# A change to a kernel

A Trainium2 kernel in Tile for eight cores. Each change is traced through the code before it is run; then its result is given, and at the end why.

## The inputs

From the reference program:

~~~python
D_MODEL = 2048
BATCH = 1
SEQ = 512
DEPTH = 1
GRID_W = 64
R_HEADS = 16
R_HEAD_DIM = 64
R_WIDTH = R_HEADS * R_HEAD_DIM
DECAY_LORA = 64
ICLR_LORA = 64
A_Q_HEADS = 16
A_KV_HEADS = 4
A_HEAD_DIM = 64
A_GROUP = A_Q_HEADS // A_KV_HEADS
A_WIDTH = A_Q_HEADS * A_HEAD_DIM
A_KV_WIDTH = A_KV_HEADS * A_HEAD_DIM
AXIS_DIM = A_HEAD_DIM // 2
Q_BLOCK = 128
ROPE_THETA = 10000.0
N_BRANCHES = 2
NORM_EPS = 1e-6
GN_EPS = 64e-5
SHIFT_SIZES = (R_WIDTH, R_WIDTH, R_WIDTH, 2 * DECAY_LORA, 2 * ICLR_LORA)
SHIFT_WIDTH = 3 * R_WIDTH + 2 * DECAY_LORA + 2 * ICLR_LORA
REST_SIZES = (R_WIDTH, A_WIDTH, A_KV_WIDTH, A_KV_WIDTH, A_WIDTH, N_BRANCHES * D_MODEL)
D_IN = SHIFT_WIDTH + 2 * R_WIDTH // 2 * 1 + 2 * A_WIDTH + 2 * A_KV_WIDTH + N_BRANCHES * D_MODEL - R_WIDTH + R_WIDTH // 1 * 0
kernel_name = "hybrid_rwkv7_axial_gqa_gated_block"
_first_inputs = setup_float32
_narrow_inputs = setup_float32
~~~

## The kernel

This version passes the check below. Parts that the changes do not touch are left out, as marked.

~~~python
from contextlib import ExitStack
import numpy as np
import ml_dtypes
import concourse.bass as bass
import concourse.tile as tile
from concourse import mybir
from concourse.masks import make_identity
BF = mybir.dt.bfloat16
F32 = mybir.dt.float32
ACT = mybir.ActivationFunctionType
ALU = mybir.AluOpType
AX = mybir.AxisListType
ALL = ("core_a", "core_b", "hbm")
GROUPS = [list(range(8))]
T, D, KT = 512, 2048, 16
NC4 = 12
KDEC = float(np.exp(-0.5))
def input_shard_spec():
    return {
        "w0": (None, None, ALL),
        "w_up": (None, None, None, ALL),
        "a0": (None, None, ALL),
# ... lines 23 to 32 left out
    }
def _constants():
    p = np.arange(128)
    ident = np.eye(128)
    blockones = (p[:, None] // 64 == p[None, :] // 64).astype(np.float64)
# ... lines 38 to 50 left out
        before = (q[:, None] < f[None, :]) if d == 0 else (q[:, None] > f[None, :])
        upto = before | (q[:, None] == f[None, :])
        after = (q[:, None] > f[None, :]) if d == 0 else (q[:, None] < f[None, :])
        masks += [-1.0 * before, 1.0 * upto, -1.0 * after]
    eye = (q[:, None] == f[None, :]).astype(np.float64)
# ... lines 56 to 59 left out
    pair = q // 2
    cs = np.concatenate([np.cos(ang)[:, pair].T, np.sin(ang)[:, pair].T], axis=1)
    return cb.astype(ml_dtypes.bfloat16), cs.astype(np.float32)
def kernel(tc, ins, outs):
    nc = tc.nc
    V, A, G, PE, SP = nc.vector, nc.scalar, nc.gpsimd, nc.tensor, nc.sync
    x, w_in, out = ins["x"], ins["w_in"], outs[0]
    pid = nc.partition_id()
    cb_np, cs_np = _constants()
    cb_d = nc.inline_tensor(cb_np, name="cbt")
    cs_d = nc.inline_tensor(cs_np, name="cst")
    stack = ExitStack()
    with stack:
        sb = stack.enter_context(tc.sbuf_pool(name="sb", bufs=1))
        mmp = stack.enter_context(tc.psum_pool(name="mm", bufs=2))
        axp = stack.enter_context(tc.psum_pool(name="aux", bufs=4))
        atp = stack.enter_context(tc.psum_pool(name="atp", bufs=2))
        def S(shape, name, dt=BF, tag=None, bufs=None):
            if tag is None:
                return sb.tile(shape, dt, name=name)
            return sb.tile(shape, dt, name=name, tag=tag, bufs=bufs)
        def aux(shape, dt=F32):
            return axp.tile(shape, dt, name="aux", tag="aux")
        def att(shape, dt=F32):
            return atp.tile(shape, dt, name="att", tag="att")
        A.preload_act_table_set("natural_log_exp_and_others")
        xt = [S([128, D], f"x{i}", tag="c4", bufs=NC4) for i in range(4)]
        prow_g = S([16, 128], "prow_g")
        prow = S([21, 128], "prow")
        mu = ins["shift_mu"]
        ident0 = S([128, 128], "ident0")
        make_identity(nc, ident0[:])
        with tc.manual_schedule(engines={mybir.EngineType.SP}):
            for i in range(4):
                SP.dma_start(out=xt[i][:], in_=x[0, i * 128:(i + 1) * 128, :])
                if i == 0:
                    SP.dma_start(out=prow_g[:], in_=ins["norm_g"][0, :].rearrange("(a p) -> a p", p=128))
        for i in range(2):
            m3 = mu[0, i, 0:3072].rearrange("(j r c) -> j r c", j=3, r=8)
            G.dma_start(out=prow[3 * i:3 * i + 3, :], in_=m3[:, bass.ds(pid, 1), :].rearrange("j r c -> j (r c)"))
            G.dma_start(out=prow[6 + 2 * i:8 + 2 * i, :], in_=mu[0, i, 3072:3328].rearrange("(j c) -> j c", j=2))
        G.dma_start(out=prow[10:12, :], in_=ins["w0"][0])
        G.dma_start(out=prow[12:14, :], in_=ins["a0"][0])
        for i, nm in enumerate(["k_k", "k_a", "r_k", "gn_w", "gn_b"]):
            G.dma_start(out=prow[14 + i:15 + i, :], in_=ins[nm][0:1, :])
        for j, nm in enumerate(["q_norm_g", "k_norm_g"]):
            for e in range(2):
                G.dma_start(out=prow[19 + j:20 + j, 64 * e:64 * e + 64], in_=ins[nm][0:1, :])
        junk = S([128, 1024], "junk", tag="c4", bufs=NC4)
        junk2 = S([128, 1024], "junk2", tag="c4", bufs=NC4)
        def loadw(name, parts, eng=SP):
            n = sum(c for _, c in parts)
            t = S([128, KT, n], name, tag="c4", bufs=NC4)
            o = 0
            for col, c in parts:
                eng.dma_start(out=t[:, :, o:o + c],
                              in_=w_in[0, :, bass.ds(col, c)].rearrange("(k p) c -> p k c", p=128))
                o += c
            return t
        def load2(name, rows, nk=KT):
            ts = []
            for i in range(nk // 8):
                t = S([128, 8, 256], f"{name}{i}", tag="c4", bufs=NC4)
                SP.dma_start(out=t[:], in_=rows[i * 1024:(i + 1) * 1024].rearrange("(k p) c -> p k c", p=128))
                ts.append(t)
            return ts
        w_lora = load2("w_lora", w_in[0, :, 3072:3328])
        w_k = loadw("w_k", [(pid * 128 + 1024, 128)])
        upw = S([128, 2, 128], "upw")
        SP.dma_start(out=upw[:, 0, :], in_=ins["w_up"][0].rearrange("d r c -> (d r) c"))
        SP.dma_start(out=upw[:, 1, :], in_=ins["a_up"][0].rearrange("d r c -> (d r) c"))
        w_r = loadw("w_r", [(pid * 128, 128)])
        cb = S([128, cb_np.shape[1]], "cb")
        SP.dma_start(out=cb[:], in_=cb_d[:, :])
        ident, blockones, center, perm = (cb[:, i * 128:(i + 1) * 128] for i in range(4))
# ... lines 135 to 138 left out
        eye = cb[:, m0 + 384: m0 + 448]
        w_v = loadw("w_v", [(pid * 128 + 2048, 128)])
        w_q = loadw("w_q", [(pid * 128 + 4352, 128)])
        kvh = pid // 2
        w_kv = loadw("w_kv", [(kvh * 64 + 5376, 64), (kvh * 64 + 5632, 64)])
        cs = S([128, 2 * T], "cs", F32, tag="PTc", bufs=1)
        SP.dma_start(out=cs[:], in_=cs_d[:, :])
        cosT, sinT = cs[:, 0:T], cs[:, T:2 * T]
        epsx = S([128, 1], "epsx", F32)
        V.memset(epsx[:], 1e-6)
        epsgn = S([128, 1], "epsgn", F32)
        V.memset(epsgn[:], 64e-5)
        ln220 = S([128, 1], "ln220", F32)
        V.memset(ln220[:], float(10.0 * np.log(2.0)))
        gT = S([128, 16], "gT", F32)
        pg = aux([128, 16], BF)
        PE.transpose(pg[:], prow_g[:], ident0[0:16, 0:16])
        V.tensor_copy(gT[:], pg[:])
        PADC = 2
        hT = S([128, KT, T + 2 * PADC], "hT", tag="hT", bufs=1)
        G.memset(hT[:, :, 0:PADC], 0.0)
        G.memset(hT[:, :, T + PADC:], 0.0)
        ssx = S([128, 4, 2], "ssx", F32)
        rsx = S([128, 4], "rsx", F32)
        for i in range(4):
            A.activation(junk[:], xt[i][:, 0:1024], ACT.Square, accum_out=ssx[:, i, 0:1])
            V.scalar_tensor_tensor(junk2[:], xt[i][:, 1024:2048], 1.0, xt[i][:, 1024:2048], ALU.mult, ALU.mult, accum_out=ssx[:, i, 1:2])
            V.tensor_tensor(rsx[:, i:i + 1], ssx[:, i, 0:1], ssx[:, i, 1:2], ALU.add)
            A.activation(rsx[:, i:i + 1], rsx[:, i:i + 1], ACT.Ln, scale=1.0 / D, bias=epsx[:])
            A.activation(rsx[:, i:i + 1], rsx[:, i:i + 1], ACT.Exp, scale=-0.5)
            V.tensor_scalar(xt[i][:], xt[i][:], rsx[:, i:i + 1], None, ALU.mult)
            lo = PADC + i * 128
            for g in range(2):
                pt = aux([128, 8, 128], BF)
                for k8 in range(8):
                    k = g * 8 + k8
                    PE.transpose(pt[:, k8, :], xt[i][:, k * 128:(k + 1) * 128], ident0[:])
                if g == 0:
                    V.tensor_tensor(hT[:, 0:8, lo:lo + 128], pt[:],
                                    gT[:, 0:8].unsqueeze(2).to_broadcast([128, 8, 128]), ALU.mult)
                else:
                    for k8 in range(8):
                        k = g * 8 + k8
                        A.activation(hT[:, k, lo:lo + 128], pt[:, k8, :], ACT.Copy, scale=gT[:, k:k + 1])
        def proj(ps, w, lo, n, c0_=0, cn=128):
            for k in range(KT):
                PE.matmul(ps, w[:, k, c0_:c0_ + cn] if not isinstance(w, list) else w[k // 8][:, k % 8, c0_:c0_ + cn], hT[:, k, PADC + lo:PADC + lo + n], start=(k == 0), stop=(k == KT - 1))
        def mmt():
            return mmp.tile([128, T], F32, name="mm", tag="mm")
        par = S([128, 21], "par", F32)
        pp = att([128, 22], BF)
        PE.transpose(pp[:, 0:21], prow[:], ident0[0:21, 0:21])
        V.tensor_copy(par[:], pp[:, 0:21])
        def pc(i):
            return par[:, i:i + 1]
        c0 = S([128, 5], "c0", F32)
        V.tensor_tensor(c0[:, 0:3], par[:, 0:3], par[:, 3:6], ALU.add)
        V.tensor_tensor(c0[:, 3:5], par[:, 6:8], par[:, 8:10], ALU.add)
        V.tensor_scalar(c0[:], c0[:], -1.0, 1.0, ALU.mult, ALU.add)
        half = S([128, 6], "half", F32)
        V.tensor_scalar(half[:, 0:4], par[:, 10:14], 0.5, None, ALU.mult)
        V.tensor_scalar(half[:, 4:5], pc(15), 0.5, None, ALU.mult)
        V.tensor_scalar(half[:, 5:6], pc(15), -0.5, 1.0, ALU.mult, ALU.add)
        qg8 = S([128, 1], "qg8", F32)
        V.tensor_scalar(qg8[:], pc(19), 0.125, None, ALU.mult)
        rkb = S([128, 128], "rkb")
        V.tensor_scalar(rkb[:], blockones, pc(16), None, ALU.mult)
        ps_l = aux([128, 2, 66])
        for j in range(2):
            for k in range(KT):
                PE.matmul(ps_l[:, j, :], w_lora[k // 8][:, k % 8, 128 * j:128 * j + 128], hT[:, k, bass.ds(pid * 64 + (PADC - 1), 66)],
                          start=(k == 0), stop=(k == KT - 1))
        lsh = S([128, 2, 64], "lsh", F32)
        lown = S([128, 2, 64], "lown")
        lps = S([128, 2, 66], "lps", F32)
        V.tensor_copy(lps[:], ps_l[:])
        for j in range(2):
            V.tensor_scalar(lsh[:, j, :], lps[:, j, 1:65], c0[:, 3 + j:4 + j], None, ALU.mult)
            V.scalar_tensor_tensor(lsh[:, j, :], lps[:, j, 0:64], pc(6 + j), lsh[:, j, :], ALU.mult, ALU.add)
            V.scalar_tensor_tensor(lsh[:, j, :], lps[:, j, 2:66], pc(8 + j), lsh[:, j, :], ALU.mult, ALU.add)
        A.activation(lown[:, 0, :], lsh[:, 0, :], ACT.Tanh)
        V.tensor_copy(lown[:, 1, :], lsh[:, 1, :])
        lall = S([128, 8, 128], "lall")
        oa_all = S([128, 8, T], "oa_all")
        PAT = "R p f -> S p R f"
        with tc.collective(replica_groups=GROUPS, shared_outs=[lall[:], oa_all[:]], sems=2) as cc1:
            cc1.remote_dma_broadcast_einops(lall[:], lown[:].rearrange("p j t -> p (j t)"), remote_sem=cc1.sems[0], repeat=PAT)
            cc1.wait_inc(cc1.sems[0], 16, acquire=[lall[:]])
        sh = [S([128, T], f"sh{j}", F32, tag="f2", bufs=9) for j in range(3)]
        shb = [S([128, T], f"shb{j}") for j in range(3)]
        for j, w in ((1, w_k), (0, w_r), (2, w_v)):
            ps = mmt()
            proj(ps[:], w, 0, T)
            A.activation(sh[j][:], ps[:], ACT.Copy, scale=c0[:, j:j + 1])
            V.scalar_tensor_tensor(sh[j][:, 1:T], ps[:, 0:T - 1], pc(j), sh[j][:, 1:T], ALU.mult, ALU.add)
            V.scalar_tensor_tensor(shb[j][:, 0:T - 1], ps[:, 1:T], pc(3 + j), sh[j][:, 0:T - 1], ALU.mult, ALU.add)
            V.tensor_copy(shb[j][:, T - 1:T], sh[j][:, T - 1:T])
        rb, kb, vb = shb
        ksqr = S([128, T], "ksqr", tag="b1", bufs=8)
        A.activation(ksqr[:], kb[:], ACT.Square, scale=pc(14))
        inv = [S([128, T], f"inv{i}", F32, tag="f2", bufs=9) for i in range(3)]
        pkk = aux([128, T])
        PE.matmul(pkk[:], blockones, ksqr[:], start=True, stop=True)
        V.tensor_scalar(inv[0][:], pkk[:], 1e-24, None, ALU.max)
        w_zr = loadw("w_zr", [(pid * 128 + 3328, 128)])
        w_za = loadw("w_za", [(pid * 128 + 5888, 128)])
        w_ga = load2("w_ga", w_in[0, :, bass.ds(pid * 256 + 8960, 256)])
        w_gr = load2("w_gr", w_in[0, :, bass.ds(pid * 256 + 6912, 256)])
        (wb_a,) = load2("wb_a", ins["w_branch_attn"][0], 8)
        (wb_r,) = load2("wb_r", ins["w_branch_rwkv"][0], 8)
        w_o = load2("w_o", ins["w_out"][0])
        xo = S([128, 4, 256], "xo")
        SP.dma_start(out=xo[:], in_=x[0, :, bass.ds(pid * 256, 256)].rearrange("(i p) c -> p i c", p=128))
        gf = S([128, 256], "gf")
        SP.dma_start(out=gf[:], in_=ins["final_norm_g"][:].unsqueeze(0).to_broadcast([128, 256]))
        smask = [S([128, T], f"smask{d}") for d in range(2)]
        for d in range(2):
            G.memset(smask[d][:], 1.0)
            edge = 0 if d == 0 else 63
            G.memset(smask[d][:].rearrange("p (n t) -> p n t", t=64)[:, :, edge:edge + 1], 0.0)
        ar, bt, kt_, E1, keff, lws, thas = [], [], [], [], [], [], []
        v3 = lambda t: t[:].rearrange("p (n t) -> p n t", t=64)
        for d in range(2):
            rows = slice(64 * d, 64 * d + 64)
            pw = aux([128, T])
            PE.matmul(pw[:].rearrange("p (r t) -> p r t", r=8), upw[rows, 0, :], lall[rows, :, 0:64], start=True, stop=True)
            lw = S([128, T], f"lw{d}", F32, tag="f2", bufs=9)
            A.activation(lw[:], pw[:], ACT.Tanh, scale=0.5, bias=half[:, d:d + 1])
            lws.append(lw)
        for d in range(2):
            rows = slice(64 * d, 64 * d + 64)
            pa = aux([128, T])
            PE.matmul(pa[:].rearrange("p (r t) -> p r t", r=8), upw[rows, 1, :], lall[rows, :, 64:128], start=True, stop=True)
            tha = S([128, T], f"tha{d}", tag="b1", bufs=8)
            last_tanh = A.activation(tha[:], pa[:], ACT.Tanh, scale=0.5, bias=half[:, 2 + d:3 + d])
            thas.append(tha)
        A.preload_act_table_set("natural_log_exp_and_others")
        A.activation(inv[0][:], inv[0][:], ACT.Ln, scale=float(2.0 ** 20))
        A.activation(inv[0][:], inv[0][:], ACT.Exp, scale=-0.5, bias=ln220[:])
        kkn = S([128, T], "kkn")
        V.scalar_tensor_tensor(kkn[:], kb[:], pc(14), inv[0][:], ALU.mult, ALU.mult)
        for d in range(2):
            lw, tha = lws[d], thas[d]
            V.tensor_scalar(lw[:], lw[:], -0.5 * KDEC, -0.5 * KDEC, ALU.mult, ALU.add)
            cum = S([128, T], f"cum{d}", F32, tag="f2", bufs=9)
            if d == 0:
                V.tensor_tensor_scan(cum[:], smask[0][:], lw[:], 0.0, ALU.mult, ALU.add)
            else:
                V.tensor_tensor_scan(cum[:, ::-1], smask[1][:, ::-1], lw[:, ::-1], 0.0, ALU.mult, ALU.add)
            e1 = S([128, 8, 65], f"e1{d}")
            o = 1 if d == 0 else 0
            G.memset(e1[:, :, 64 * d:64 * d + 1], 1.0)
            A.activation(e1[:, :, o:o + 64], v3(cum), ACT.Exp)
            e2 = S([128, T], f"e2{d}", tag="b1", bufs=8)
            A.activation(e2[:], cum[:], ACT.Exp, scale=-1.0)
            inc, exc = e1[:, :, o:o + 64], e1[:, :, 1 - o:65 - o]
            ar_d = S([128, 2, 8, 64], f"ar{d}")
            sg = S([128, T], f"sg{d}", tag="b1", bufs=8)
            V.tensor_scalar(sg[:], tha[:], 0.5, 0.5, ALU.mult, ALU.add)
            bt_d = S([128, T], f"bt{d}")
            V.tensor_tensor(sg[:], sg[:], kkn[:], ALU.mult)
            V.tensor_tensor(bt_d[:], sg[:], e2[:], ALU.mult)
            V.tensor_tensor(ar_d[:, 0], v3(kkn), exc, ALU.mult)
            V.tensor_tensor(ar_d[:, 1], v3(rb), inc, ALU.mult)
            ke = S([128, T], f"ke{d}")
            G.tensor_scalar(ke[:], tha[:], half[:, 4:5], half[:, 5:6], ALU.mult, ALU.add)
            G.tensor_tensor(ke[:], ke[:], kb[:], ALU.mult)
            kt_d = S([128, T], f"kt{d}")
            (V if d == 0 else G).tensor_tensor(kt_d[:], ke[:], e2[:], ALU.mult)
            ar.append(ar_d); bt.append(bt_d); kt_.append(kt_d); E1.append(e1); keff.append(ke)
        kes = S([128, T], "kes", tag="b1", bufs=8)
        G.tensor_tensor(kes[:], keff[0][:], keff[1][:], ALU.add)
        G.tensor_tensor(kes[:], kes[:], rb[:], ALU.mult)
        pcf = aux([128, T])
        PE.matmul(pcf[:], rkb[:], kes[:], start=True, stop=True)
        cvb = S([128, T], "cvb", F32)
        V.tensor_tensor(cvb[:], pcf[:], vb[:], ALU.mult)
        V.tensor_scalar(cvb[:], cvb[:], pc(18), None, ALU.add)
        vt = S([128, 4, 128], "vt")
        RH = [S([128, 2, 4, 2, 64], f"RH{d}") for d in range(2)]
        btt = [S([128, 4, 128], f"btt{d}") for d in range(2)]
        ktt = [S([128, 4, 128], f"ktt{d}") for d in range(2)]
        def tr4(srcs):
            p_ = aux([128, 4, 128], BF)
            for b in range(4):
                PE.transpose(p_[:, b, :], srcs(b), ident)
            return p_
        p_ = tr4(lambda b: vb[:, b * 128:(b + 1) * 128])
        A.copy(vt[:], p_[:])
        O_loc = S([128, 8, 64], "oloc", F32)
        Rp = [S([128, 8, 64], f"Rp{d}") for d in range(2)]
        PTm = [S([128, 8, 64], f"PTm{d}") for d in range(2)]
        Qh = [S([128, 8, 64], f"Qh{d}", F32) for d in range(2)]
        units = [(h, b, cp) for b in range(4) for cp in range(2) for h in range(2)]
        dunits = [(h, b, cp) for h in range(2) for b in range(4) for cp in range(2)]
        AM, KM, NM, XT = [], [], [], []
# ... lines 335 to 369 left out
        cur = []
# ... lines 371 to 375 left out
        for j in range(5):
            for d in range(2):
                Pc, PTc, Xc = cur[d]
                pP = aux([128, 2, 4, 64])
                for h, b, cp in dunits:
                    PE.matmul(pP[hs(cp), h, b, :], PTc[hs(cp), h, b, :], Pc[hs(cp), h, b, :], start=True, stop=True)
                Pn = S([128, 2, 4, 64], f"P{d}_{j}", tag=f"P{d}", bufs=2)
                A.copy(Pn[:], pP[:])
                PTn = None
                if j < 4:
                    pPT = aux([128, 2, 4, 64])
                    for h, b, cp in dunits:
                        PE.matmul(pPT[hs(cp), h, b, :], Pc[hs(cp), h, b, :], PTc[hs(cp), h, b, :], start=True, stop=True)
                    PTn_t = S([128, 2, 4, 64], f"PT{d}_{j}", tag=f"PT{d}", bufs=2)
                    (A.copy if d == 0 else V.tensor_copy)(PTn_t[:], pPT[:])
                    PTn = PTn_t[:]
                pX = aux([128, 2, 4, 64])
                for h, b, cp in dunits:
                    PE.matmul(pX[hs(cp), h, b, :], Pn[hs(cp), h, b, :], Xc[hs(cp), h, b, :], start=True, stop=True)
                Xn = S([128, 2, 4, 64], f"X{d}_{j + 1}", tag=f"X{d}", bufs=2)
                V.tensor_tensor(Xn[:], pX[:], Xc[:], ALU.add)
                cur[d] = (Pn[:], PTn, Xn)
        for d in range(2):
            pZ = aux([128, 2, 4, 64])
            for h, b, cp in dunits:
                PE.matmul(pZ[hs(cp), h, b, :], KM[d][hs(cp), h, b, 0, :], vt[hs(cp), b, hs(h)], start=True, stop=True)
            A.copy(RH[d][:, :, :, 1, :], pZ[:])
        Sst = [S([128, 8, 64], f"Sst{d}") for d in range(2)]
        for d in range(2):
            XTd = cur[d][2]
            WU = S([128, 2, 4, 2, 64], f"WU{d}")
            for h in range(2):
                pW = aux([128, 4, 2, 64])
                for b in range(4):
                    for cp in range(2):
                        PE.matmul(pW[hs(cp), b, :, :], XTd[hs(cp), h, b, :], RH[d][hs(cp), h, b, :, :], start=True, stop=True)
                if h == 0:
                    A.copy(WU[:, h], pW[:])
                else:
                    V.tensor_copy(WU[:, h], pW[:])
            pRP = [aux([128, 2, 4, 64]) for _ in range(2)]
            for b in range(4):
                for h in range(2):
                    for cp in range(2):
                        PE.matmul(pRP[cp][hs(h), 0, b, :], WU[hs(cp), h, b, 0, :], AM[d][hs(cp), h, b, 1, :], start=True, stop=True)
                        PE.matmul(pRP[cp][hs(h), 1, b, :], WU[hs(cp), h, b, 0, :], btt[d][hs(cp), b, hs(h)], start=True, stop=True)
            ar_v = ar[d][:, 1].rearrange("p (b c) t -> p b c t", c=2)
            Rp_v = Rp[d][:].rearrange("p (b c) t -> p b c t", c=2)
            PT_v = PTm[d][:].rearrange("p (b c) t -> p b c t", c=2)
            Qh_v = Qh[d][:].rearrange("p (b c) t -> p b c t", c=2)
            Ol_v = O_loc[:].rearrange("p (b c) t -> p b c t", c=2)
            dcol = 64 if d == 0 else 0
            Dc = E1[d][:, :, dcol:dcol + 1].rearrange("p (b c) o -> p b c o", c=2)
            for cp in range(2):
                V.tensor_tensor(PT_v[:, :, cp, :], eye.unsqueeze(1).to_broadcast([128, 4, 64]), pRP[cp][:, 1], ALU.subtract)
                V.tensor_tensor(Rp_v[:, :, cp, :], ar_v[:, :, cp, :], pRP[cp][:, 0], ALU.subtract)
            pQO = [aux([128, 2, 4, 64]) for _ in range(2)]
            for b in range(4):
                for h in range(2):
                    for cp in range(2):
                        U0 = WU[hs(cp), h, b, 1, :]
                        vv = vt[hs(cp), b, hs(h)]
                        PE.matmul(pQO[cp][hs(h), 0, b, :], btt[d][hs(cp), b, hs(h)], U0, start=True, stop=False)
                        PE.matmul(pQO[cp][hs(h), 0, b, :], ktt[d][hs(cp), b, hs(h)], vv, start=False, stop=True)
                        PE.matmul(pQO[cp][hs(h), 1, b, :], U0, AM[d][hs(cp), h, b, 1, :], start=True, stop=False)
                        PE.matmul(pQO[cp][hs(h), 1, b, :], vv, KM[d][hs(cp), h, b, 1, :], start=False, stop=True)
            for cp in range(2):
                V.tensor_tensor(Qh_v[:, :, cp, :], pQO[cp][:, 0], Dc[:, :, cp, :].to_broadcast([128, 4, 64]), ALU.mult)
                if d == 0:
                    A.copy(Ol_v[:, :, cp, :], pQO[cp][:, 1])
                else:
                    V.tensor_tensor(Ol_v[:, :, cp, :], pQO[cp][:, 1], Ol_v[:, :, cp, :], ALU.add)
            order = list(range(8)) if d == 0 else list(range(7, -1, -1))
            V.tensor_copy(Sst[d][:, order[1], :], Qh[d][:, order[0], :])
            for i in range(1, 7):
                n, nx = order[i], order[i + 1]
                pS = aux([128, 64])
                for h in range(2):
                    PE.matmul(pS[hs(h), :], PTm[d][hs(h), n, :], Sst[d][hs(h), n, :], start=True, stop=True)
                V.scalar_tensor_tensor(Sst[d][:, nx, :], pS[:], E1[d][:, n, dcol:dcol + 1], Qh[d][:, n, :], ALU.mult, ALU.add)
        ps_q = mmt()
        proj(ps_q[:], w_q, 0, T)
        qg = S([128, T], "qg", tag="b1", bufs=8)
        qsq = S([128, T], "qsq", tag="b1", bufs=8)
        A.activation(qsq[:], ps_q[:], ACT.Square)
        A.activation(qg[:], ps_q[:], ACT.Copy, scale=qg8[:])
        ps_kv = mmt()
        proj(ps_kv[:], w_kv, 0, T)
        kg = S([64, T], "kg", tag="b1", bufs=8)
        ksq = S([64, T], "ksq", tag="b1", bufs=8)
        va = S([128, T], "va")
        A.activation(ksq[:], ps_kv[0:64, :], ACT.Square)
        A.activation(kg[:], ps_kv[0:64, :], ACT.Copy, scale=par[0:64, 20:21])
        V.tensor_copy(va[64:128, :], ps_kv[64:128, :])
        for i, (lhs, sq) in ((1, (blockones, qsq)), (2, (ones64, ksq))):
            p_ = att([128, T])
            PE.matmul(p_[:], lhs, sq[:], start=True, stop=True)
            if i == 1:
                A.preload_act_table_set("natural_log_exp_and_others")
            A.activation(inv[i][:], p_[:], ACT.Ln, scale=1.0 / 64, bias=epsx[:])
            A.activation(inv[i][:], inv[i][:], ACT.Exp, scale=-0.5)
        rot = []
        for i, (lhs1, lhs2, src, nm) in enumerate(((None, perm, qg, "q"), (dup, dperm, kg, "k"))):
# ... lines 479 to 499 left out
        PT = S([128, 2, 4, T], "PT", tag="PTc", bufs=1)
        for qt in range(4):
            for e in range(2):
# ... lines 503 to 505 left out
                nm = sb.tile([128, 1], F32, name=f"nm{qt}{e}")
                V.tensor_reduce(nm[:], psc[:], AX.X, ALU.max, negate=True)
                pe_ = S([128, T], f"pe{qt}{e}", tag="pe", bufs=3)
                sm = sb.tile([128, 1], F32, name=f"sm{qt}{e}")
# ... lines 510 to 574 left out
        cc2 = stack.enter_context(cc2_cm)
        def gather2(i, dst, src):
            cc2.remote_dma_broadcast_einops(dst, src, remote_sem=cc2.sems[i], repeat=PAT)
            cc2.wait_inc(cc2.sems[i], 16, acquire=[dst])
        gather2(0, or_all[:], orr[:])
        for i in range(4):
# ... lines 581 to 616 left out
~~~

## The check

Each version is built for the chip and then run in the instruction-level simulator with its race detector on. The run must end, and the outputs must be finite and agree with the reference within bounds. A version can fail by a data race, a semaphore race, a deadlock, NaN or inf, wrong values, a read of memory that it has not written, or a refusal by the build. The simulator fills memory that was never written with NaN and refuses most reads of bytes that still belong to an earlier tile. Tile gives a tile its slot at its first write; tiles of one tag take their slots in the order in which the code first writes them, while other ready work may be reordered; a deadlock over slots is found when the kernel is built.

## Change 1, to the kernel above

~~~diff
--- before.py
+++ after.py
@@ -89,24 +89,31 @@
         mu = ins["shift_mu"]
         ident0 = S([128, 128], "ident0")
         make_identity(nc, ident0[:])
-        with tc.manual_schedule(engines={mybir.EngineType.SP}):
-            for i in range(4):
-                SP.dma_start(out=xt[i][:], in_=x[0, i * 128:(i + 1) * 128, :])
-                if i == 0:
-                    SP.dma_start(out=prow_g[:], in_=ins["norm_g"][0, :].rearrange("(a p) -> a p", p=128))
-        for i in range(2):
+        ET = mybir.EngineType
+        phase1 = ExitStack()
+        phase1.enter_context(tc.manual_schedule(engines={ET.SP, ET.PE, ET.Activation, ET.DVE}))
+        def ldx(i):
+            SP.dma_start(out=xt[i][:], in_=x[0, i * 128:(i + 1) * 128, :])
+        def ldmu(i):
             m3 = mu[0, i, 0:3072].rearrange("(j r c) -> j r c", j=3, r=8)
-            G.dma_start(out=prow[3 * i:3 * i + 3, :], in_=m3[:, bass.ds(pid, 1), :].rearrange("j r c -> j (r c)"))
-            G.dma_start(out=prow[6 + 2 * i:8 + 2 * i, :], in_=mu[0, i, 3072:3328].rearrange("(j c) -> j c", j=2))
-        G.dma_start(out=prow[10:12, :], in_=ins["w0"][0])
-        G.dma_start(out=prow[12:14, :], in_=ins["a0"][0])
+            SP.dma_start(out=prow[3 * i:3 * i + 3, :], in_=m3[:, bass.ds(pid, 1), :].rearrange("j r c -> j (r c)"))
+            SP.dma_start(out=prow[6 + 2 * i:8 + 2 * i, :], in_=mu[0, i, 3072:3328].rearrange("(j c) -> j c", j=2))
+        ldx(0)
+        SP.dma_start(out=prow_g[:], in_=ins["norm_g"][0, :].rearrange("(a p) -> a p", p=128))
+        ldx(1)
+        ldmu(0)
+        ldx(2)
+        ldmu(1)
+        ldx(3)
+        SP.dma_start(out=prow[10:12, :], in_=ins["w0"][0])
+        SP.dma_start(out=prow[12:14, :], in_=ins["a0"][0])
         for i, nm in enumerate(["k_k", "k_a", "r_k", "gn_w", "gn_b"]):
-            G.dma_start(out=prow[14 + i:15 + i, :], in_=ins[nm][0:1, :])
+            SP.dma_start(out=prow[14 + i:15 + i, :], in_=ins[nm][0:1, :])
         for j, nm in enumerate(["q_norm_g", "k_norm_g"]):
-            for e in range(2):
-                G.dma_start(out=prow[19 + j:20 + j, 64 * e:64 * e + 64], in_=ins[nm][0:1, :])
-        junk = S([128, 1024], "junk", tag="c4", bufs=NC4)
-        junk2 = S([128, 1024], "junk2", tag="c4", bufs=NC4)
+            SP.dma_start(out=prow[19 + j:20 + j, :].rearrange("o (e c) -> o e c", e=2),
+                         in_=ins[nm][0:1, :].unsqueeze(1).to_broadcast([1, 2, 64]))
+        junk = S([128, 1024], "junk", tag="f2", bufs=9)
+        junk2 = S([128, 1024], "junk2", tag="f2", bufs=9)
         def loadw(name, parts, eng=SP):
             n = sum(c for _, c in parts)
             t = S([128, KT, n], name, tag="c4", bufs=NC4)
@@ -160,26 +167,34 @@
         G.memset(hT[:, :, T + PADC:], 0.0)
         ssx = S([128, 4, 2], "ssx", F32)
         rsx = S([128, 4], "rsx", F32)
-        for i in range(4):
+        dg = S([128, 4, 128], "dg")
+        def stats(i):
             A.activation(junk[:], xt[i][:, 0:1024], ACT.Square, accum_out=ssx[:, i, 0:1])
             V.scalar_tensor_tensor(junk2[:], xt[i][:, 1024:2048], 1.0, xt[i][:, 1024:2048], ALU.mult, ALU.mult, accum_out=ssx[:, i, 1:2])
             V.tensor_tensor(rsx[:, i:i + 1], ssx[:, i, 0:1], ssx[:, i, 1:2], ALU.add)
             A.activation(rsx[:, i:i + 1], rsx[:, i:i + 1], ACT.Ln, scale=1.0 / D, bias=epsx[:])
             A.activation(rsx[:, i:i + 1], rsx[:, i:i + 1], ACT.Exp, scale=-0.5)
-            V.tensor_scalar(xt[i][:], xt[i][:], rsx[:, i:i + 1], None, ALU.mult)
+            V.tensor_scalar(dg[:, i, :], ident0[:], rsx[:, i:i + 1], None, ALU.mult)
+        stats(0)
+        for i in range(4):
             lo = PADC + i * 128
-            for g in range(2):
-                pt = aux([128, 8, 128], BF)
-                for k8 in range(8):
-                    k = g * 8 + k8
-                    PE.transpose(pt[:, k8, :], xt[i][:, k * 128:(k + 1) * 128], ident0[:])
-                if g == 0:
-                    V.tensor_tensor(hT[:, 0:8, lo:lo + 128], pt[:],
-                                    gT[:, 0:8].unsqueeze(2).to_broadcast([128, 8, 128]), ALU.mult)
-                else:
-                    for k8 in range(8):
-                        k = g * 8 + k8
-                        A.activation(hT[:, k, lo:lo + 128], pt[:, k8, :], ACT.Copy, scale=gT[:, k:k + 1])
+            pts = []
+            for g in range(4):
+                pt = aux([128, 4, 128])
+                pts.append(pt)
+                for k4 in range(4):
+                    k = g * 4 + k4
+                    PE.matmul(pt[:, k4, :], xt[i][:, k * 128:(k + 1) * 128], dg[:, i, :], start=True, stop=True)
+            if i < 3:
+                stats(i + 1)
+            for g in range(4):
+                nv = (4, 4, 2, 0)[g]
+                if nv:
+                    V.tensor_tensor(hT[:, g * 4:g * 4 + nv, lo:lo + 128], pts[g][:, 0:nv, :],
+                                    gT[:, g * 4:g * 4 + nv].unsqueeze(2).to_broadcast([128, nv, 128]), ALU.mult)
+                for k4 in range(nv, 4):
+                    k = g * 4 + k4
+                    A.activation(hT[:, k, lo:lo + 128], pts[g][:, k4, :], ACT.Copy, scale=gT[:, k:k + 1])
         def proj(ps, w, lo, n, c0_=0, cn=128):
             for k in range(KT):
                 PE.matmul(ps, w[:, k, c0_:c0_ + cn] if not isinstance(w, list) else w[k // 8][:, k % 8, c0_:c0_ + cn], hT[:, k, PADC + lo:PADC + lo + n], start=(k == 0), stop=(k == KT - 1))
@@ -201,8 +216,6 @@
         V.tensor_scalar(half[:, 5:6], pc(15), -0.5, 1.0, ALU.mult, ALU.add)
         qg8 = S([128, 1], "qg8", F32)
         V.tensor_scalar(qg8[:], pc(19), 0.125, None, ALU.mult)
-        rkb = S([128, 128], "rkb")
-        V.tensor_scalar(rkb[:], blockones, pc(16), None, ALU.mult)
         ps_l = aux([128, 2, 66])
         for j in range(2):
             for k in range(KT):
@@ -210,36 +223,109 @@
                           start=(k == 0), stop=(k == KT - 1))
         lsh = S([128, 2, 64], "lsh", F32)
         lown = S([128, 2, 64], "lown")
-        lps = S([128, 2, 66], "lps", F32)
-        V.tensor_copy(lps[:], ps_l[:])
         for j in range(2):
-            V.tensor_scalar(lsh[:, j, :], lps[:, j, 1:65], c0[:, 3 + j:4 + j], None, ALU.mult)
-            V.scalar_tensor_tensor(lsh[:, j, :], lps[:, j, 0:64], pc(6 + j), lsh[:, j, :], ALU.mult, ALU.add)
-            V.scalar_tensor_tensor(lsh[:, j, :], lps[:, j, 2:66], pc(8 + j), lsh[:, j, :], ALU.mult, ALU.add)
+            A.activation(lsh[:, j, :], ps_l[:, j, 1:65], ACT.Copy, scale=c0[:, 3 + j:4 + j])
+            V.scalar_tensor_tensor(lsh[:, j, :], ps_l[:, j, 0:64], pc(6 + j), lsh[:, j, :], ALU.mult, ALU.add)
+            dst = lsh if j == 0 else lown
+            V.scalar_tensor_tensor(dst[:, j, :], ps_l[:, j, 2:66], pc(8 + j), lsh[:, j, :], ALU.mult, ALU.add)
         A.activation(lown[:, 0, :], lsh[:, 0, :], ACT.Tanh)
-        V.tensor_copy(lown[:, 1, :], lsh[:, 1, :])
         lall = S([128, 8, 128], "lall")
         oa_all = S([128, 8, T], "oa_all")
         PAT = "R p f -> S p R f"
         with tc.collective(replica_groups=GROUPS, shared_outs=[lall[:], oa_all[:]], sems=2) as cc1:
             cc1.remote_dma_broadcast_einops(lall[:], lown[:].rearrange("p j t -> p (j t)"), remote_sem=cc1.sems[0], repeat=PAT)
             cc1.wait_inc(cc1.sems[0], 16, acquire=[lall[:]])
+        smask = [S([128, T], f"smask{d}") for d in range(2)]
+        for d in range(2):
+            G.memset(smask[d][:], 1.0)
+            edge = 0 if d == 0 else 63
+            G.memset(smask[d][:].rearrange("p (n t) -> p n t", t=64)[:, :, edge:edge + 1], 0.0)
         sh = [S([128, T], f"sh{j}", F32, tag="f2", bufs=9) for j in range(3)]
         shb = [S([128, T], f"shb{j}") for j in range(3)]
-        for j, w in ((1, w_k), (0, w_r), (2, w_v)):
-            ps = mmt()
-            proj(ps[:], w, 0, T)
+        rb, kb, vb = shb
+        v3 = lambda t: t[:].rearrange("p (n t) -> p n t", t=64)
+        def shift(j, ps):
             A.activation(sh[j][:], ps[:], ACT.Copy, scale=c0[:, j:j + 1])
             V.scalar_tensor_tensor(sh[j][:, 1:T], ps[:, 0:T - 1], pc(j), sh[j][:, 1:T], ALU.mult, ALU.add)
             V.scalar_tensor_tensor(shb[j][:, 0:T - 1], ps[:, 1:T], pc(3 + j), sh[j][:, 0:T - 1], ALU.mult, ALU.add)
             V.tensor_copy(shb[j][:, T - 1:T], sh[j][:, T - 1:T])
-        rb, kb, vb = shb
+        lws, thas, cums, E1, e2s, ar, bt, kt_, keff = [], [], [], [], [], [], [], [], []
+        ps_k = mmt()
+        proj(ps_k[:], w_k, 0, T)
+        ps_r = mmt()
+        proj(ps_r[:, 0:256], w_r, 0, 256)
+        pws, pas = [], []
+        for d in range(2):
+            rows = slice(64 * d, 64 * d + 64)
+            pw = aux([128, T])
+            PE.matmul(pw[:].rearrange("p (r t) -> p r t", r=8), upw[rows, 0, :], lall[rows, :, 0:64], start=True, stop=True)
+            pws.append(pw)
+        for d in range(2):
+            rows = slice(64 * d, 64 * d + 64)
+            pa = aux([128, T])
+            PE.matmul(pa[:].rearrange("p (r t) -> p r t", r=8), upw[rows, 1, :], lall[rows, :, 64:128], start=True, stop=True)
+            pas.append(pa)
+        shift(1, ps_k)
+        for d in range(2):
+            lw = S([128, T], f"lw{d}", F32, tag="f2", bufs=9)
+            A.activation(lw[:], pws[d][:], ACT.Tanh, scale=0.5, bias=half[:, d:d + 1])
+            lws.append(lw)
         ksqr = S([128, T], "ksqr", tag="b1", bufs=8)
         A.activation(ksqr[:], kb[:], ACT.Square, scale=pc(14))
+        for d in range(2):
+            tha = S([128, T], f"tha{d}", tag="b1", bufs=8)
+            A.activation(tha[:], pas[d][:], ACT.Tanh, scale=0.5, bias=half[:, 2 + d:3 + d])
+            thas.append(tha)
         inv = [S([128, T], f"inv{i}", F32, tag="f2", bufs=9) for i in range(3)]
         pkk = aux([128, T])
         PE.matmul(pkk[:], blockones, ksqr[:], start=True, stop=True)
-        V.tensor_scalar(inv[0][:], pkk[:], 1e-24, None, ALU.max)
+        proj(ps_r[:, 256:512], w_r, 256, 256)
+        for d in range(2):
+            V.tensor_scalar(lws[d][:], lws[d][:], -0.5 * KDEC, -0.5 * KDEC, ALU.mult, ALU.add)
+            cum = S([128, T], f"cum{d}", F32, tag="f2", bufs=9)
+            if d == 0:
+                V.tensor_tensor_scan(cum[:], smask[0][:], lws[d][:], 0.0, ALU.mult, ALU.add)
+                V.tensor_scalar(inv[0][:], pkk[:], 1e-24, None, ALU.max)
+            else:
+                V.tensor_tensor_scan(cum[:, ::-1], smask[1][:, ::-1], lws[d][:, ::-1], 0.0, ALU.mult, ALU.add)
+            cums.append(cum)
+            e1 = S([128, 8, 65], f"e1{d}")
+            G.memset(e1[:, :, 64 * d:64 * d + 1], 1.0)
+            E1.append(e1)
+            e2s.append(S([128, T], f"e2{d}", tag="b1", bufs=8))
+        A.preload_act_table_set("natural_log_exp_and_others")
+        A.activation(inv[0][:], inv[0][:], ACT.Ln, scale=float(2.0 ** 20))
+        A.activation(inv[0][:], inv[0][:], ACT.Exp, scale=-0.5, bias=ln220[:])
+        kkn = S([128, T], "kkn")
+        V.scalar_tensor_tensor(kkn[:], kb[:], pc(14), inv[0][:], ALU.mult, ALU.mult)
+        for d in range(2):
+            o = 1 - d
+            A.activation(E1[d][:, :, o:o + 64], v3(cums[d]), ACT.Exp)
+            A.activation(e2s[d][:], cums[d][:], ACT.Exp, scale=-1.0)
+        ps_v = mmt()
+        proj(ps_v[:], w_v, 0, T)
+        for d in range(2):
+            o = 1 - d
+            tha, e1, e2 = thas[d], E1[d], e2s[d]
+            inc, exc = e1[:, :, o:o + 64], e1[:, :, 1 - o:65 - o]
+            ar_d = S([128, 2, 8, 64], f"ar{d}")
+            sg = S([128, T], f"sg{d}", tag="b1", bufs=8)
+            V.tensor_scalar(sg[:], tha[:], 0.5, 0.5, ALU.mult, ALU.add)
+            bt_d = S([128, T], f"bt{d}")
+            V.tensor_tensor(sg[:], sg[:], kkn[:], ALU.mult)
+            V.tensor_tensor(bt_d[:], sg[:], e2[:], ALU.mult)
+            V.tensor_tensor(ar_d[:, 0], v3(kkn), exc, ALU.mult)
+            if d == 0:
+                shift(0, ps_r)
+            V.tensor_tensor(ar_d[:, 1], v3(rb), inc, ALU.mult)
+            ke = S([128, T], f"ke{d}")
+            G.tensor_scalar(ke[:], tha[:], half[:, 4:5], half[:, 5:6], ALU.mult, ALU.add)
+            G.tensor_tensor(ke[:], ke[:], kb[:], ALU.mult)
+            kt_d = S([128, T], f"kt{d}")
+            (V if d == 0 else G).tensor_tensor(kt_d[:], ke[:], e2[:], ALU.mult)
+            ar.append(ar_d); bt.append(bt_d); kt_.append(kt_d); keff.append(ke)
+        shift(2, ps_v)
+        phase1.close()
         w_zr = loadw("w_zr", [(pid * 128 + 3328, 128)])
         w_za = loadw("w_za", [(pid * 128 + 5888, 128)])
         w_ga = load2("w_ga", w_in[0, :, bass.ds(pid * 256 + 8960, 256)])
@@ -251,64 +337,11 @@
         SP.dma_start(out=xo[:], in_=x[0, :, bass.ds(pid * 256, 256)].rearrange("(i p) c -> p i c", p=128))
         gf = S([128, 256], "gf")
         SP.dma_start(out=gf[:], in_=ins["final_norm_g"][:].unsqueeze(0).to_broadcast([128, 256]))
-        smask = [S([128, T], f"smask{d}") for d in range(2)]
-        for d in range(2):
-            G.memset(smask[d][:], 1.0)
-            edge = 0 if d == 0 else 63
-            G.memset(smask[d][:].rearrange("p (n t) -> p n t", t=64)[:, :, edge:edge + 1], 0.0)
-        ar, bt, kt_, E1, keff, lws, thas = [], [], [], [], [], [], []
-        v3 = lambda t: t[:].rearrange("p (n t) -> p n t", t=64)
-        for d in range(2):
-            rows = slice(64 * d, 64 * d + 64)
-            pw = aux([128, T])
-            PE.matmul(pw[:].rearrange("p (r t) -> p r t", r=8), upw[rows, 0, :], lall[rows, :, 0:64], start=True, stop=True)
-            lw = S([128, T], f"lw{d}", F32, tag="f2", bufs=9)
-            A.activation(lw[:], pw[:], ACT.Tanh, scale=0.5, bias=half[:, d:d + 1])
-            lws.append(lw)
-        for d in range(2):
-            rows = slice(64 * d, 64 * d + 64)
-            pa = aux([128, T])
-            PE.matmul(pa[:].rearrange("p (r t) -> p r t", r=8), upw[rows, 1, :], lall[rows, :, 64:128], start=True, stop=True)
-            tha = S([128, T], f"tha{d}", tag="b1", bufs=8)
-            last_tanh = A.activation(tha[:], pa[:], ACT.Tanh, scale=0.5, bias=half[:, 2 + d:3 + d])
-            thas.append(tha)
-        A.preload_act_table_set("natural_log_exp_and_others")
-        A.activation(inv[0][:], inv[0][:], ACT.Ln, scale=float(2.0 ** 20))
-        A.activation(inv[0][:], inv[0][:], ACT.Exp, scale=-0.5, bias=ln220[:])
-        kkn = S([128, T], "kkn")
-        V.scalar_tensor_tensor(kkn[:], kb[:], pc(14), inv[0][:], ALU.mult, ALU.mult)
-        for d in range(2):
-            lw, tha = lws[d], thas[d]
-            V.tensor_scalar(lw[:], lw[:], -0.5 * KDEC, -0.5 * KDEC, ALU.mult, ALU.add)
-            cum = S([128, T], f"cum{d}", F32, tag="f2", bufs=9)
-            if d == 0:
-                V.tensor_tensor_scan(cum[:], smask[0][:], lw[:], 0.0, ALU.mult, ALU.add)
-            else:
-                V.tensor_tensor_scan(cum[:, ::-1], smask[1][:, ::-1], lw[:, ::-1], 0.0, ALU.mult, ALU.add)
-            e1 = S([128, 8, 65], f"e1{d}")
-            o = 1 if d == 0 else 0
-            G.memset(e1[:, :, 64 * d:64 * d + 1], 1.0)
-            A.activation(e1[:, :, o:o + 64], v3(cum), ACT.Exp)
-            e2 = S([128, T], f"e2{d}", tag="b1", bufs=8)
-            A.activation(e2[:], cum[:], ACT.Exp, scale=-1.0)
-            inc, exc = e1[:, :, o:o + 64], e1[:, :, 1 - o:65 - o]
-            ar_d = S([128, 2, 8, 64], f"ar{d}")
-            sg = S([128, T], f"sg{d}", tag="b1", bufs=8)
-            V.tensor_scalar(sg[:], tha[:], 0.5, 0.5, ALU.mult, ALU.add)
-            bt_d = S([128, T], f"bt{d}")
-            V.tensor_tensor(sg[:], sg[:], kkn[:], ALU.mult)
-            V.tensor_tensor(bt_d[:], sg[:], e2[:], ALU.mult)
-            V.tensor_tensor(ar_d[:, 0], v3(kkn), exc, ALU.mult)
-            V.tensor_tensor(ar_d[:, 1], v3(rb), inc, ALU.mult)
-            ke = S([128, T], f"ke{d}")
-            G.tensor_scalar(ke[:], tha[:], half[:, 4:5], half[:, 5:6], ALU.mult, ALU.add)
-            G.tensor_tensor(ke[:], ke[:], kb[:], ALU.mult)
-            kt_d = S([128, T], f"kt{d}")
-            (V if d == 0 else G).tensor_tensor(kt_d[:], ke[:], e2[:], ALU.mult)
-            ar.append(ar_d); bt.append(bt_d); kt_.append(kt_d); E1.append(e1); keff.append(ke)
         kes = S([128, T], "kes", tag="b1", bufs=8)
         G.tensor_tensor(kes[:], keff[0][:], keff[1][:], ALU.add)
         G.tensor_tensor(kes[:], kes[:], rb[:], ALU.mult)
+        rkb = S([128, 128], "rkb")
+        G.tensor_scalar(rkb[:], blockones, pc(16), None, ALU.mult)
         pcf = aux([128, T])
         PE.matmul(pcf[:], rkb[:], kes[:], start=True, stop=True)
         cvb = S([128, T], "cvb", F32)
@@ -401,9 +434,9 @@
                 PE.matmul(pZ[hs(cp), h, b, :], KM[d][hs(cp), h, b, 0, :], vt[hs(cp), b, hs(h)], start=True, stop=True)
             A.copy(RH[d][:, :, :, 1, :], pZ[:])
         Sst = [S([128, 8, 64], f"Sst{d}") for d in range(2)]
-        for d in range(2):
-            XTd = cur[d][2]
-            WU = S([128, 2, 4, 2, 64], f"WU{d}")
+        WUs = [S([128, 2, 4, 2, 64], f"WU{d}") for d in range(2)]
+        for d in range(2):
+            XTd, WU = cur[d][2], WUs[d]
             for h in range(2):
                 pW = aux([128, 4, 2, 64])
                 for b in range(4):
@@ -413,22 +446,25 @@
                     A.copy(WU[:, h], pW[:])
                 else:
                     V.tensor_copy(WU[:, h], pW[:])
+        pair = lambda t: t.rearrange("p (b c) t -> p b c t", c=2)
+        Dcs = []
+        for d in range(2):
+            WU = WUs[d]
             pRP = [aux([128, 2, 4, 64]) for _ in range(2)]
             for b in range(4):
                 for h in range(2):
                     for cp in range(2):
                         PE.matmul(pRP[cp][hs(h), 0, b, :], WU[hs(cp), h, b, 0, :], AM[d][hs(cp), h, b, 1, :], start=True, stop=True)
                         PE.matmul(pRP[cp][hs(h), 1, b, :], WU[hs(cp), h, b, 0, :], btt[d][hs(cp), b, hs(h)], start=True, stop=True)
-            ar_v = ar[d][:, 1].rearrange("p (b c) t -> p b c t", c=2)
-            Rp_v = Rp[d][:].rearrange("p (b c) t -> p b c t", c=2)
-            PT_v = PTm[d][:].rearrange("p (b c) t -> p b c t", c=2)
-            Qh_v = Qh[d][:].rearrange("p (b c) t -> p b c t", c=2)
-            Ol_v = O_loc[:].rearrange("p (b c) t -> p b c t", c=2)
             dcol = 64 if d == 0 else 0
-            Dc = E1[d][:, :, dcol:dcol + 1].rearrange("p (b c) o -> p b c o", c=2)
+            Dcs.append(pair(E1[d][:, :, dcol:dcol + 1]))
             for cp in range(2):
-                V.tensor_tensor(PT_v[:, :, cp, :], eye.unsqueeze(1).to_broadcast([128, 4, 64]), pRP[cp][:, 1], ALU.subtract)
-                V.tensor_tensor(Rp_v[:, :, cp, :], ar_v[:, :, cp, :], pRP[cp][:, 0], ALU.subtract)
+                V.tensor_tensor(pair(PTm[d][:])[:, :, cp, :], eye.unsqueeze(1).to_broadcast([128, 4, 64]), pRP[cp][:, 1], ALU.subtract)
+                V.tensor_tensor(pair(Rp[d][:])[:, :, cp, :], pair(ar[d][:, 1])[:, :, cp, :], pRP[cp][:, 0], ALU.subtract)
+        orders = [list(range(8)), list(range(7, -1, -1))]
+        Ol_v = pair(O_loc[:])
+        for d in range(2):
+            WU = WUs[d]
             pQO = [aux([128, 2, 4, 64]) for _ in range(2)]
             for b in range(4):
                 for h in range(2):
@@ -440,15 +476,16 @@
                         PE.matmul(pQO[cp][hs(h), 1, b, :], U0, AM[d][hs(cp), h, b, 1, :], start=True, stop=False)
                         PE.matmul(pQO[cp][hs(h), 1, b, :], vv, KM[d][hs(cp), h, b, 1, :], start=False, stop=True)
             for cp in range(2):
-                V.tensor_tensor(Qh_v[:, :, cp, :], pQO[cp][:, 0], Dc[:, :, cp, :].to_broadcast([128, 4, 64]), ALU.mult)
+                V.tensor_tensor(pair(Qh[d][:])[:, :, cp, :], pQO[cp][:, 0], Dcs[d][:, :, cp, :].to_broadcast([128, 4, 64]), ALU.mult)
                 if d == 0:
                     A.copy(Ol_v[:, :, cp, :], pQO[cp][:, 1])
                 else:
                     V.tensor_tensor(Ol_v[:, :, cp, :], pQO[cp][:, 1], Ol_v[:, :, cp, :], ALU.add)
-            order = list(range(8)) if d == 0 else list(range(7, -1, -1))
-            V.tensor_copy(Sst[d][:, order[1], :], Qh[d][:, order[0], :])
-            for i in range(1, 7):
-                n, nx = order[i], order[i + 1]
+            V.tensor_copy(Sst[d][:, orders[d][1], :], Qh[d][:, orders[d][0], :])
+        for i in range(1, 7):
+            for d in range(2):
+                n, nx = orders[d][i], orders[d][i + 1]
+                dcol = 64 if d == 0 else 0
                 pS = aux([128, 64])
                 for h in range(2):
                     PE.matmul(pS[hs(h), :], PTm[d][hs(h), n, :], Sst[d][hs(h), n, :], start=True, stop=True)
~~~

### Trace

1. Hunks in order.
 - Hunk 1: one `manual_schedule` over SP, PE, Activation and DVE opens, held by `phase1`. The `prow` loads move from G to SP, and the two half-row loads of each norm gain become one broadcast DMA. `junk` and `junk2` move from tag c4 to f2.
 - Hunk 2: `dg` [128,4,128] bf16 is new. Transposes become matmuls against `dg`, with four aux banks per x tile and `stats` one tile ahead.
 - Hunk 3: `rkb` leaves this place.
 - Hunk 4: `lps` is gone and `ps_l` is read directly. `smask` moves up. Projections, tanh, scans and gates are re-ordered, `ps_r` is built in two halves, and `phase1.close()` ends the region.
 - Hunk 5: the old block goes, and `rkb` is built on G.
 - Hunks 6 to 8: WU, pRP, pQO and the state chain become separate loops over d, the chain alternating d.

2. Loads. Does SP now have to cast, which the Trainium skill's DMA page allows only from GpSimd? The input dtypes are not printed as such. SP already fills bf16 tiles from `x`, `norm_g`, `w_up` and `final_norm_g`; no printed line shows that `shift_mu`, `w0` or `k_k` differ. This stays a small residue. The rows 0-2, 6-7, 3-5, 8-9, 10-11, 12-13, 14-18, 19, 20 cover all 21 rows of `prow`. The broadcast has out [1,2,64] and in [1,2,64], repeating only on the source, so each destination element is named once.

3. Tag c4, 12 slots. Inside the region: xt 4, w_lora 2, w_k, w_r, w_v, w_q, w_kv, which make 11. Thus SP, in fixed order, never waits for a slot there. After the close, w_zr is the 12th and w_za the 13th. Through w_o there are 21, so nine reuses: xt0-3, both w_lora, w_k, w_r, w_v. Every last reader of those is a PE, A or V instruction before the close.

4. Tag f2, 9 slots of 2048 B; `junk` is 1024 bf16, also 2048 B. First writes in code order: junk, junk2, sh1 (`shift(1, ps_k)`), lw0, lw1, cum0, inv0 (inside d=0, after cum0), cum1, sh0. That is nine. sh2 is the tenth and takes a slot of `junk`, last written in `stats(3)`. inv1 and inv2 follow and find junk2 and sh1 finished. Can V, in order, block on sh2 while holding the release? `stats(3)` is far ahead on both engines, so no.

5. Tag b1, 8 slots: ksqr, tha0, tha1, e2_0, e2_1, sg0, sg1, kes. Exactly eight. The ninth, qg, takes ksqr's slot, whose reader is the `pkk` matmul.

6. Aux banks in the x loop. `pg` takes one; g=0..2 of i=0 take three; g=3 waits for `V.tensor_copy(gT[:], pg[:])`, which stands on V before `stats(0)`. For i=1, PE waits for the evacuation of i=0. V and A reach that after `stats(1)`, which needs only xt1, `ident0` and `epsx`, not PE's new banks. For i=3 no further stats are issued. Each bank holds 4·128·4 = 2048 B, so one matmul group never crosses a bank.

7. Values of the new transpose. `PE.matmul(pt[:, k4, :], xt[i][...], dg[:, i, :])` gives, at feature f and token t, xt[t,f]·rsx[t], because `dg` is diagonal. All 128 columns of `dg[:, i]` are written by the tensor_scalar on `ident0` first. The scale is rounded to bf16 once, in place of rounding the scaled x: an error of the same order. `start=True` in later column groups clears bits, not data, as the Trainium skill's PSUM page says, and each group is a single matmul.

8. Evacuation: `nv = (4, 4, 2, 0)[g]`. g=0 and 1 go wholly to V, g=3 wholly to A, and g=2 is split: V reads columns 0-1, A reads 2-3 of the same bank. Could the two reads collide? Both name one tile `pts[2]`, and Tile orders same-bank accesses of two engines within a tensor; V comes first in code, and A then waits. The same ordering covers `ps_l`, where A's read for j=1 meets V's reads for j=0. All 16 k are written for each i, so hT is full.

9. `ps_l` direct: each scalar_tensor_tensor has one PSUM tensor, one SBUF tensor and a pointer scalar, so the one-PSUM-input limit holds. For j=1 the destination is `lown[:, 1]`; for j=0, `lsh`, then Tanh writes `lown[:, 0]`. Both halves exist before the broadcast.

10. PE order after it: ps_k, ps_r[0:256], pw0, pw1, pa0, pa1, pkk, ps_r[256:512], ps_v. Is there a cycle with A and V?
 - ps_l needs one bank of i=3, evacuated without it. pa1 may need ps_l's bank, freed before `lown` completes, which the collective precedes.
 - pkk needs pw0's bank (A: lw0 Tanh) and ksqr. A runs shift(1) copy, lw0, lw1, ksqr, tha0, tha1. ksqr needs V's shift(1), which needs only ps_k. V reaches lws0 after that.
 - V's inv0 needs pkk; A's Ln needs V's inv0; nothing ahead of pkk on PE needs either.
 - ps_v takes ps_k's mm bank, freed by shift(1).
 The waits all point backwards.

11. ps_r in halves: the second `start=True` clears the bits of columns 0:256, whose group has already stopped, and their data remain. A and V read it in `shift(0, ps_r)`, after both.

12. Gate loop. d=0: o=1, G sets e1 column 0, A writes 1:65, exc is 0:64. d=1: o=0, G sets column 64, A writes 0:64, exc is 1:65. `rb` is read by `ar_d[:, 1]` only after `shift(0)`, placed at d=0. V's kt_d at d=0 waits for G's ke, which needs tha0, `half` and kb, all earlier. `vb` is complete from shift(2) before its first reader, the cvb multiply.

13. `rkb` on G: `blockones`, `par` and `rkb` are all SBUF, written before the rkb matmul. Legal for GpSimd.

14. Chain. pW, pRP and pQO are at most two live tiles per step in four banks, each evacuated without the next. pQO groups close before another opens in the same bank and partitions. O_loc: d=0 copies, d=1 adds, in that order. Chain at i=1: d=0 has n=1, nx=2; d=1 has n=6, nx=5. At i=4: n=4, nx=5 and n=3, nx=2. At i=6: n=6, nx=7 and n=1, nx=0. Slots `orders[d][1]` are copied beforehand, so every Sst read has a writer. `dcol` is recomputed inside.

15. Names: `last_tanh`, `order`, `Dc` and the `_v` views vanish or change; of them the printed lines afterwards use only `Ol_v`, which is defined again. Lines 335-375 and 510-574 are left out. SBUF grows by about half a KiB (dg 1024 B less lps 528 B), and the total cannot be formed.

16. Weighing. No place reached a failure. The riskiest new access is the fixed order of PE against the four aux banks around `pkk`, closed by `A.activation(lw[:], pws[d][:], ...)`, which frees pw0 without needing pkk. What remains is the collective inside the manual region and input dtypes on SP, neither contradicted by a printed line. The forecast is a pass.

Verdict before the run: it passes the check (chance of passing: 75 in 100).

### Result

The version passed the check.

## Why change 1 passed

A near version deadlocked:

~~~text
concourse.bass_interp.DeadlockException: Deadlock detected!
Tile junk2_146 (needed by I-186, InstTensorScalarPtr from kernel.py::173) is waiting for a slot of tag 'c4' of pool 'sb' (bufs=12); all of that tag's slots are held by junk_145, w_k_151, w_kv_164, w_lora0_147, w_lora1_149, w_q_162, w_r_156, w_v_160, x0_114, x1_115, x2_116, x3_117.
If the tiles on a line above must be live at the same time, raise bufs= for their tag or give some of them another tag.
Core 0, ins I-187, InstTensorTensor from kernel.py::174 deadlocked waiting for instruction I-186, InstTensorScalarPtr from kernel.py::173 to complete in instruction I-187
[cut]
~~~

From that version to this one:

~~~diff
--- before.py
+++ after.py
@@ -113,6 +113,6 @@
             SP.dma_start(out=prow[19 + j:20 + j, :].rearrange("o (e c) -> o e c", e=2),
                          in_=ins[nm][0:1, :].unsqueeze(1).to_broadcast([1, 2, 64]))
-        junk = S([128, 1024], "junk", tag="c4", bufs=NC4)
-        junk2 = S([128, 1024], "junk2", tag="c4", bufs=NC4)
+        junk = S([128, 1024], "junk", tag="f2", bufs=9)
+        junk2 = S([128, 1024], "junk2", tag="f2", bufs=9)
         def loadw(name, parts, eng=SP):
             n = sum(c for _, c in parts)
~~~

The tightest place is tag c4, with 12 slots. Before `phase1.close()` the passing version writes 11 c4 tiles: four x, two w_lora, w_k, w_r, w_v, w_q and w_kv. Keeping `junk` and `junk2` there makes 13. The message lists exactly the 11 plus `junk` as holders, with `junk2` waiting.

The rule from the message and the code: a slot must be freed by work that does not itself need the waiting tile. The 186 instruction is the first write of `junk2`, on `V.scalar_tensor_tensor(junk2[:], ...)`; I-187, the `rsx` add, waits for it. With A in fixed order, `junk` is not released: A's Ln on `rsx` needs that add, and the Squares of `stats(1)` to `stats(3)` stand behind it. The x tiles need `dg`, made after the add; the weights need `hT`, made from those matmuls.

The earlier passing kernel had the same 13 tiles. There only SP was in `manual_schedule`, so A's four Squares, needing only the x tiles, could likely run first and free `junk`.

Here `junk = S([128, 1024], "junk", tag="f2", bufs=9)` and its twin take 2048 B f2 slots. They are the first two of nine tiles written before `sh2`, and both are finished after `stats(3)`.

On a chip. No chip run of this version is shown, and a pass in the simulator leaves that open.

The trace in hindsight. The forecast was right. Steps 3 and 4 decided it: 11 tiles in c4's 12 slots, then nine first writes in f2 before `sh2`; both recount correctly. Neither said that 13 in c4 would block.

Step 4 is false in "Can V, in order, block on sh2": `shift` first writes `sh[j]` with `A.activation`, so A would wait. Step 5 is false in "The ninth, qg": in the printed lines `qsq` is written before `qg`. That ksqr's slot is the one reused is a guess, and lines 335 to 369 and 371 to 375 are left out. Step 10 has the order reversed in "which the collective precedes": the broadcast reads `lown`, so the collective follows it, and `ps_l` is freed by the last read that writes `lown[:, 1]`. Its "which needs only ps_k" is also incomplete: V's part of `shift(1)` reads `sh[1]` too, which A's copy writes first.

Step 16 ranked the aux banks riskiest; the near run broke in c4. The pass settles, for the simulator, the doubts about dtypes on SP and the collective inside the manual region.

To carry over. When more engines are put under `manual_schedule`, recount each tag's tiles first written before the earliest release, and check that no release stands on a fixed queue behind the write that waits for its slot.
